# A change to a kernel

A Trainium2 kernel in raw Bass. Each change is traced through the code before it is run; then its result is given, and at the end why.

## The inputs

From the reference program:

~~~python
D_MODEL = 2048
BATCH = 1
SEQ = 256
DEPTH = 1
N_ATTN_HEADS = 8
HEAD_DIM = 128
ATTN_WIDTH = N_ATTN_HEADS * HEAD_DIM
POOL_WIDTH = D_MODEL - ATTN_WIDTH
POOL_WINDOWS = (2, 4, 8, 16)
N_POOL_GROUPS = len(POOL_WINDOWS)
POOL_GROUP_DIM = POOL_WIDTH // N_POOL_GROUPS
MIX_WIDTH = ATTN_WIDTH + POOL_WIDTH
IN_PROJ_WIDTH = 3 * ATTN_WIDTH + POOL_WIDTH
MOBA_BLOCK = 256
MOBA_TOPK = 3
Q_CHUNK = 32
ROT_DIM = HEAD_DIM // 4
ROPE_THETA = 500000.0
D_FF = 5632
EPS = 1e-6
NEG_INF = -1e30
MAX_POS_OFFSET = 1024
kernel_name = "hymba_moba_pool_macaron_layer"
_drawn_inputs = setup_inputs
def setup_inputs(seed: int = 0) -> dict:
    key = jax.random.key(seed)
    ks = jax.random.split(key, 20)
    f32 = jnp.float32
    def normal(k, shape, fan_in):
        return jax.random.normal(k, shape, f32) * (fan_in ** -0.5)
    def gain(k, shape):
        return 1.0 + 0.02 * jax.random.normal(k, shape, f32)
    x = jax.random.normal(ks[0], (BATCH, SEQ, D_MODEL), f32)
    offsets = jax.random.randint(ks[1], (BATCH, 1), 0, MAX_POS_OFFSET, dtype=jnp.int32)
    positions = (jnp.arange(SEQ, dtype=jnp.int32)[None, :] + offsets).astype(jnp.int32)
    return {
        "x": x,
        "positions": positions,
        "norm_ffn1": gain(ks[2], (DEPTH, D_MODEL)),
        "w1_gate": normal(ks[3], (DEPTH, D_MODEL, D_FF), D_MODEL),
        "w1_up": normal(ks[4], (DEPTH, D_MODEL, D_FF), D_MODEL),
        "w1_down": normal(ks[5], (DEPTH, D_FF, D_MODEL), D_FF),
        "norm_mix": gain(ks[6], (DEPTH, D_MODEL)),
        "w_in": normal(ks[7], (DEPTH, D_MODEL, IN_PROJ_WIDTH), D_MODEL),
        "pool_w": normal(ks[8], (DEPTH, N_POOL_GROUPS, POOL_GROUP_DIM, POOL_GROUP_DIM), POOL_GROUP_DIM),
        "pool_scale": 1.0 + 0.1 * jax.random.normal(ks[9], (DEPTH, POOL_WIDTH), f32),
        "w_out": normal(ks[10], (DEPTH, MIX_WIDTH, D_MODEL), MIX_WIDTH),
        "norm_ffn2": gain(ks[11], (DEPTH, D_MODEL)),
        "w2_gate": normal(ks[12], (DEPTH, D_MODEL, D_FF), D_MODEL),
        "w2_up": normal(ks[13], (DEPTH, D_MODEL, D_FF), D_MODEL),
        "w2_down": normal(ks[14], (DEPTH, D_FF, D_MODEL), D_FF),
        "norm_final": gain(ks[15], (D_MODEL,)),
    }
def setup_inputs(seed=0):
    import zlib
    import numpy as np
    out = dict(_drawn_inputs(seed))
    spreads = {}
    factors = {'norm_ffn1': 6.471, 'norm_mix': 5.027, 'norm_ffn2': 8.0, 'norm_final': 2.747}
    for name, (base, spread) in spreads.items():
        noise = np.random.default_rng([zlib.crc32(name.encode()), seed]).standard_normal(out[name].shape)
        drawn = base * np.exp(spread * noise) if base else spread * noise
        out[name] = __import__('jax').numpy.asarray(drawn.astype(out[name].dtype))
    for name, factor in factors.items():
        out[name] = (out[name] * factor).astype(out[name].dtype)
    return out
~~~

## The kernel

This version passes the check below. Parts that the changes do not touch are left out, as marked.

~~~python
from contextlib import ExitStack
import numpy as np
import concourse.bass as bass
from concourse import mybir
F32 = mybir.dt.float32
F32R = mybir.dt.float32r
I32 = mybir.dt.int32
ALU = mybir.AluOpType
ACT = mybir.ActivationFunctionType
AX_X = mybir.AxisListType.X
P = 128
D = 2048
S = 256
FF = 5632
HEADS = 8
HD = 128
AW = HEADS * HD
WINDOWS = (2, 4, 8, 16)
GROUPS = len(WINDOWS)
ROT = HD // 4
THETA = 500000.0
EPS = 1e-6
MASKED = -1e30
SCALE = HD ** -0.5
KT = D // P
FT = FF // P
SB = 4
QCOLS = SB * P
GATE_SBS = FF // QCOLS
PIECE_K = 2
SB_PIECES = KT // PIECE_K
DOWN_PAIRS = KT // 2
DOWN_COLS = 2 * P
DOWN_CHUNKS = [(11 * a + b, n) for a in range(4) for b, n in ((0, 6), (6, 5))]
DOWN_PIECES = [(11 * a + b, n) for a in range(4) for b, n in ((0, 3), (3, 3), (6, 3), (9, 2))]
PAIR_PIECES = len(DOWN_PIECES)
RAW_SLOTS = 4
SPLIT_SLOTS = 4
TURN = 2 * RAW_SLOTS
PIECE = PIECE_K * QCOLS
FFN_TURNS = (2 * GATE_SBS * SB_PIECES + DOWN_PAIRS * PAIR_PIECES) // TURN
GATE_TURNS = 2 * GATE_SBS * SB_PIECES // TURN
MID_TURNS = 12
Q0, K0, Q1, K1, V0, V1, U0, U1, W0 = range(0, 72, 8)
MID_PIECES = MID_TURNS * TURN
HEAD_STEP = 3
SCORES_AT, TURN_AT, VALUES_AT = 36, 39, 43
POOL_HI_AT, POOL_LO_AT = 67, 68
W0_ORDER = (0, 1, 3, 2)
TWO_PI = 2 * np.pi
PI_A = 6.28125
PI_B = float(np.float32(np.round((TWO_PI - PI_A) * 2.0 ** 20) / 2.0 ** 20))
PI_C = float(np.float32(TWO_PI - PI_A - PI_B))
ROUND_MAGIC = 1.5 * 2.0 ** 23
PI_32 = float(np.nextafter(np.float32(np.pi), np.float32(0)))
def layer_kernel(nc, x, positions, norm_ffn1, w1_gate, w1_up, w1_down, norm_mix, w_in, pool_w,
                 pool_scale, w_out, norm_ffn2, w2_gate, w2_up, w2_down, norm_final,
                 c_ident, c_mask, c_ratio, c_freq, out):
    with ExitStack() as ctx:
        place = [(nc.sbuf_base + 31) // 32 * 32]
        def at(name, shape, dt, offset=None):
            size = 4
            for n in shape[1:]:
                size *= n
            if offset is None:
                offset = place[0]
                place[0] += (size + 31) // 32 * 32
            return nc.alloc_sbuf_tensor_at(name, shape, dt, offset=offset)
        xT = at("xT", [P, KT, S], F32)
# ... lines 70 to 72 left out
        h_at = place[0]
        h = at("h", [P, FT, 2 * S], F32R)
        h32 = at("h32", [P, FT, 2 * S], F32, h_at)
        raw = at("raw", [P, RAW_SLOTS, 2 * PIECE], F32)
# ... lines 77 to 82 left out
        ident = at("ident", [P, P], F32)
        gains = at("gains", [P, 4 * KT + 8], F32)
# ... lines 85 to 87 left out
        rows = at("rows", [P, 2, D], F32, h_at)
# ... lines 89 to 107 left out
        negmax = at("negmax", [P, 2, 2], F32)
        rowsum = at("rowsum", [P, 2, 2], F32)
        rowinv = at("rowinv", [P, 2, 2], F32)
        freq = at("freq", [ROT, 2], F32)
        assert place[0] <= h_at + FT * 2 * S * 4, place[0] - h_at
        place[0] = end
        gain_rows = at("gain_rows", [4 * KT + 8, P], F32, h_at + 16384)
        banks = ctx.enter_context(nc.psum_tensor("banks", [P, 8, 512], F32))
        def sem(name):
            return ctx.enter_context(nc.semaphore(name))
        const_landed = sem("const_landed")
        x_landed = [sem(f"x_landed{j}") for j in range(4)]
        mixconst_landed = sem("mixconst_landed")
        raw_landed = [sem(f"raw_landed{j}") for j in range(RAW_SLOTS)]
        hi_ready = sem("hi_ready")
        lo_ready = sem("lo_ready")
        piece_used = sem("piece_used")
        ones_ready = sem("ones_ready")
        gains_turned = sem("gains_turned")
        gains_ready = sem("gains_ready")
        x_turned = sem("x_turned")
        quad_read = sem("quad_read")
        x_updated = sem("x_updated")
        act_hi_ready = sem("act_hi_ready")
        act_ready = sem("act_ready")
        half_copied = sem("half_copied")
        gate_scaled = sem("gate_scaled")
        silu_ready = sem("silu_ready")
# ... lines 136 to 172 left out
        attn_ready = sem("attn_ready")
        final_turned = sem("final_turned")
        row_scaled_act = sem("row_scaled_act")
        row_scaled_dve = sem("row_scaled_dve")
        out_stored = sem("out_stored")
        ffns = [
            dict(gate=w1_gate, up=w1_up, down=w1_down, turn=0, sb=0, upd=4, act=0),
            dict(gate=w2_gate, up=w2_up, down=w2_down, turn=FFN_TURNS + MID_TURNS,
                 sb=2 * GATE_SBS + DOWN_PAIRS + 10, upd=4 + DOWN_PAIRS + 4, act=2 * KT),
        ]
        MID_TURN = FFN_TURNS
        MID_SB = 2 * GATE_SBS + DOWN_PAIRS
        MID_UPD = 4 + DOWN_PAIRS
        END_TURN = 2 * FFN_TURNS + MID_TURNS
        FINAL_UPD = 4 + 2 * DOWN_PAIRS + 4
        gain_of = lambda norm, k: gains[:, norm * KT + k:norm * KT + k + 1]
        block = ctx.enter_context(nc.Block())
        @block.sync
        def _(sp):
            def load(dst, src, turn, c, wait=True):
                if wait:
                    sp.wait_ge(lo_ready, turn * TURN + 2 * c - 2 * RAW_SLOTS + 2)
                sp.dma_start(dst, src).then_inc(raw_landed[c % RAW_SLOTS], 16)
            def load_wide(w, kc, col, turn, c, wait=True):
                load(raw[:, c % RAW_SLOTS, :].rearrange("p (t n) -> p t n", n=QCOLS),
                     w[kc * 4 * P:(kc + 1) * 4 * P, bass.ds(col, QCOLS)]
                     .rearrange("(t p) n -> p t n", p=P), turn, c, wait)
            def load_gate_up(f, i, first):
                turn = f["turn"] + 2 * i
                for c in range(8):
                    load_wide(f["gate"] if c < 4 else f["up"], c % 4, i * QCOLS, turn, c,
                              not (first and c < RAW_SLOTS))
            def load_down_two(f, i):
                turn = f["turn"] + GATE_TURNS + 4 * i
                for c in range(16):
                    k, n = DOWN_CHUNKS[c % 8]
                    load(raw[:, c % RAW_SLOTS, 0:n * DOWN_COLS]
                         .rearrange("p (t n) -> p t n", n=DOWN_COLS),
                         f["down"][k * P:(k + n) * P,
                                   bass.ds(i * 2 * DOWN_COLS + (c // 8) * DOWN_COLS, DOWN_COLS)]
                         .rearrange("(t p) n -> p t n", p=P), turn, c)
            for f in ffns:
                load_gate_up(f, 0, f["turn"] == 0)
                with sp.Fori(1, GATE_SBS) as i:
                    load_gate_up(f, i, False)
                with sp.Fori(0, DOWN_PAIRS // 2) as i:
                    load_down_two(f, i)
                if f["turn"] == 0:
                    for c in range(4 * MID_TURNS):
                        sb, kc = c // 4, c % 4
                        if c < 32:
                            col = (0, AW, QCOLS, AW + QCOLS, 2 * AW, 2 * AW + QCOLS,
                                   3 * AW + QCOLS, 3 * AW)[sb]
                            load_wide(w_in, kc, col, MID_TURN, c)
                        else:
                            load_wide(w_out, W0_ORDER[kc], (sb - 8) * QCOLS, MID_TURN, c)
            for j in range(4):
                sp.wait_ge(row_scaled_act, j + 1)
                sp.wait_ge(row_scaled_dve, j + 1)
                sp.dma_start(out[:, j * 512:(j + 1) * 512].rearrange("(t p) n -> p t n", p=P),
                             rows[:, :, j * 512:(j + 1) * 512]).then_inc(out_stored, 16)
            sp.wait_ge(out_stored, 4 * 16)
        @block.tensor
        def _(pe):
            def multiply(turn, p, bank, tiles, k_first, width, operand, last_tile):
                s = p % SPLIT_SLOTS
                pe.wait_ge(lo_ready, turn * TURN + p + 1)
                for b in range(width // P):
                    for j, k in enumerate(tiles):
# ... lines 242 to 245 left out
                        mm = pe.matmul(banks[:, bank + b, 0:S], w_lo[:, s, w],
                                       operand[:, k, 0:S], start=False, stop=last,
                                       skip_group_check=True)
                mm.then_inc(piece_used, 1)
            def multiply_sb(turn, p, quad, operand=None, act_from=None):
                n = p % SB_PIECES
                if act_from is not None:
                    pe.wait_ge(act_ready, act_from + PIECE_K * (n + 1))
                multiply(turn, p, 4 * quad, (PIECE_K * n, PIECE_K * n + 1), 0, QCOLS,
                         act if operand is None else operand, KT - 1)
            def sum_squares(norm, cols):
                pe.wait_ge(squares_taken, 8 * (norm + 1))
                pe.wait_ge(ones_ready, 1)
                b = 4
                if norm < 3:
                    for half in range(2):
                        mm = pe.matmul(banks[:, b, 0:S], ones[:, :],
                                       square_sum[:, half * S:(half + 1) * S],
                                       start=half == 0, stop=half == 1)
                if cols:
                    for t in range(2):
                        for half in range(2):
                            mm = pe.matmul(banks[:, b, S + t:S + t + 1],
                                           square_sum[:, half * S + t * P:half * S + (t + 1) * P],
                                           ones[:, 0:1], start=half == 0, stop=half == 1)
                mm.then_inc(sumsq_ready, 1)
            def gate_up(f, i, first):
                turn, m = f["turn"] + 2 * i, f["sb"] + 2 * i
                if f["turn"] or not first:
                    pe.wait_ge(quad_read, m - 1)
                for p in range(8):
                    multiply_sb(turn, p, 0, act_from=f["act"] if first else None)
                if first:
                    if f["turn"]:
                        pe.wait_ge(quad_read, m)
                    sum_squares(0 if f["turn"] == 0 else 2, False)
                    pe.wait_ge(meansq_ready, 1 if f["turn"] == 0 else 3)
                else:
                    pe.wait_ge(quad_read, m)
                for p in range(8, 16):
                    multiply_sb(turn, p, 1)
            def down_two(f, i):
                turn, m = f["turn"] + GATE_TURNS + 4 * i, f["sb"] + 2 * GATE_SBS + 2 * i
                hs = 0 if f["turn"] == 0 else GATE_SBS
                for p in range(2 * PAIR_PIECES):
                    quad = p // PAIR_PIECES
                    if p % PAIR_PIECES == 0:
                        pe.wait_ge(quad_read, m + quad - 1)
                    k, n = DOWN_PIECES[p % PAIR_PIECES]
                    if quad == 0:
                        pe.wait_ge(h_ready, hs + (k + n - 1) // SB + 1)
                    multiply(turn, p, 4 * quad, range(k, k + n), 0, DOWN_COLS, h, FT - 1)
            def multiply_rows(p, vb):
                n, s = p % SB_PIECES, p % SPLIT_SLOTS
                pe.wait_ge(lo_ready, MID_TURN * TURN + p + 1)
                for t in range(2):
                    bank = banks[:, 2 - 2 * vb + t, :]
                    hi, lo = slice(t * P, (t + 1) * P), slice(S + t * P, S + (t + 1) * P)
                    for j in range(PIECE_K):
# ... lines 305 to 308 left out
                        mm = pe.matmul(bank, act[:, k, hi], w_lo[:, s, w], start=False,
                                       stop=k == KT - 1)
                mm.then_inc(piece_used, 1)
            def head_scores(hd):
                if hd == 0:
                    pe.wait_ge(quad_read, MID_SB + 4)
                pe.wait_ge(qk_ready, 2 if hd < 4 else 4)
                if hd >= 2:
                    pe.wait_ge(scores_masked, hd - 1)
                for t in range(2):
                    mm = pe.matmul(banks[:, 4 + hd % 2, t * S:(t + 1) * S],
                                   qk[:, hd, t * P:(t + 1) * P], qk[:, HEADS + hd, :],
                                   start=True, stop=True)
                mm.then_inc(scores_ready, 1)
            def head_turn(hd):
                pe.wait_ge(probs_ready, hd + 1)
                if hd >= 1:
                    pe.wait_ge(probsT_ready, hd)
                for j, (q, k) in enumerate(((0, 0), (1, 0), (1, 1))):
                    mm = pe.transpose(banks[:, 6, j * P:(j + 1) * P],
                                      probs[:, hd % 2, q * S + k * P:q * S + (k + 1) * P],
                                      ident[:, :])
                mm.then_inc(probs_turned, 1)
            def head_values(hd):
                pe.wait_ge(probsT_ready, hd + 1)
                pe.wait_ge(v_ready, 2 if hd < 4 else 4)
                if hd >= 1:
                    pe.wait_ge(attn_ready, hd)
                d = slice(hd * HD, (hd + 1) * HD)
                pe.matmul(banks[:, 7, 0:S], v[:, 0, d], probsT[:, hd % 2, 0:S],
                          start=True, stop=False, skip_group_check=True)
                pe.matmul(banks[:, 7, P:S], v[:, 1, d], probsT[:, hd % 2, S:S + P],
                          start=False, stop=True, skip_group_check=True).then_inc(values_ready, 1)
            def mix_groups(gs, done, n):
                pe.wait_ge(done, n)
                pe.wait_ge(attn_ready, HEADS)
                if gs[0] == 0:
                    pe.wait_ge(pool_mix_ready, 4)
                for g in gs:
                    for db in range(2):
                        for c in range(2):
                            mm = pe.matmul(banks[:, 4 + 2 * (g % 2) + db, 0:S],
                                           pool_w_sb[:, g, c, db * P:(db + 1) * P],
                                           u[:, 2 * g + c, :], start=c == 0, stop=c == 1)
                        mm.then_inc(pool_mixed, 1)
            def middle():
                for p in range(MID_PIECES):
# ... lines 356 to 374 left out
                    else:
                        sb, n = (p - W0) // 8, p % 8
                        if n == 0:
                            pe.wait_ge(quad_read, MID_SB + 6 if sb == 0 else MID_SB + 5 + sb)
                        k = 4 * W0_ORDER[n // 2] + PIECE_K * (n % 2)
                        if sb == 0:
# ... lines 381 to 389 left out
                    if (p - VALUES_AT) % HEAD_STEP == 0 and 0 <= (p - VALUES_AT) // HEAD_STEP < HEADS:
                        head_values((p - VALUES_AT) // HEAD_STEP)
                    if p == POOL_HI_AT:
                        mix_groups((2, 3), pooled_hi_groups, 2)
                    if p == POOL_LO_AT:
                        mix_groups((0, 1), pooled_lo_groups, 2)
            pe.wait_ge(const_landed, 16 * 6)
            pe.transpose(banks[:, 7, 0:4 * KT + 8], gain_rows[:, :],
                         ident[0:4 * KT + 8, 0:4 * KT + 8]).then_inc(gains_turned, 1)
            pe.wait_ge(gains_ready, 1)
            for j in range(4):
                pe.wait_ge(x_landed[j], 16)
                for k in range(4 * j, 4 * j + 4):
                    for t in range(2):
                        mm = pe.transpose(banks[:, k // 2, (k % 2) * S + t * P:(k % 2) * S + (t + 1) * P],
                                          rows[:, t, k * P:(k + 1) * P], ident[:, :])
                mm.then_inc(x_turned, 1)
            pe.wait_ge(x_updated, 4)
            for f in ffns:
                gate_up(f, 0, True)
                with pe.Fori(1, GATE_SBS) as i:
                    gate_up(f, i, False)
                with pe.Fori(0, DOWN_PAIRS // 2) as i:
                    down_two(f, i)
                if f["turn"] == 0:
                    middle()
            pe.wait_ge(quad_read, ffns[1]["sb"] + 2 * GATE_SBS + DOWN_PAIRS)
            sum_squares(3, True)
            for j in range(4):
                pe.wait_ge(act_hi_ready, 3 * KT + 4 * j + 4)
                if j == 0:
                    pe.wait_ge(meansq_ready, 4)
                for t in range(2):
                    for k in range(4):
                        mm = pe.transpose(banks[:, 4 * t + j, k * P:(k + 1) * P],
                                          act32[:, 4 * j + k, t * P:(t + 1) * P], ident[:, :])
                mm.then_inc(final_turned, 1)
        @block.scalar
        def _(act_e):
            def round_piece(turn, p, n, width, fresh=False):
                s = p % SPLIT_SLOTS
                if p % 2 == 0:
                    act_e.wait_ge(raw_landed[(p // 2) % RAW_SLOTS], (turn + p // TURN + 1) * 16)
                if not (fresh and p < SPLIT_SLOTS):
                    act_e.wait_ge(piece_used, turn * TURN + p - SPLIT_SLOTS + 1)
                off, n = piece_span(p, n, width)
                act_e.activation(w_hi[:, s, 0:n], raw[:, (p // 2) % RAW_SLOTS, off:off + n],
                                 ACT.Copy).then_inc(hi_ready, 1)
            def copy_half(quad, tiles, dst, count):
                act_e.wait_ge(piece_used, count)
                act_e.activation(dst, banks[:, 4 * quad:4 * quad + tiles, S:2 * S],
                                 ACT.Copy).then_inc(half_copied, 1)
            def feed(norm, k, n, upd):
                act_e.wait_ge(x_updated, upd)
                for j in range(n):
                    if norm < 3:
                        act_e.activation(act[:, bass.ds(k + j, 1), 0:S], xT[:, bass.ds(k + j, 1), :],
                                         ACT.Copy, scale=gains[:, bass.ds(k + norm * KT + j, 1)])\
                             .then_inc(act_hi_ready, 1)
                    else:
                        act_e.activation(act32[:, bass.ds(k + j, 1), 0:S], xT[:, bass.ds(k + j, 1), :],
                                         ACT.Copy, scale=gains[:, bass.ds(k + norm * KT + j, 1)])\
                             .then_inc(act_hi_ready, 1)
            def square(k, done=None):
                if done is not None:
                    act_e.wait_ge(squares_taken, done)
                act_e.activation(squares[:, :].rearrange("p (a q) -> p a q", a=2),
                                 xT[:, bass.ds(k, 2), :], ACT.Square).then_inc(squares_ready, 1)
            def square_roots(norm):
                act_e.wait_ge(meansq_ready, norm + 1)
                if norm in COL_NORMS:
                    ins = act_e.activation(col_tmp[:, 0, :], r_col[:, :], ACT.Sqrt)
                if norm in ROW_NORMS:
                    ins = act_e.activation(squares[:, 0:S], r_row[:, :], ACT.Sqrt)
                ins.then_inc(roots_ready, 1)
            def gate_up(f, i, first):
                turn, m = f["turn"] + 2 * i, f["sb"] + 2 * i
                fi = (0 if f["turn"] == 0 else GATE_SBS) + i
                fresh = first and f["turn"] == 0
                for p in range(16):
                    if p == 14:
                        act_e.wait_ge(gate_scaled, fi + 1)
                    round_piece(turn, p, PIECE_K, QCOLS, fresh)
                    if fresh and p < 8 and p % 2 == 1:
                        j = p // 2
                        feed(0, 4 * j, 4, j + 1)
                        square(4 * j, 2 * j if j else None)
                        square(4 * j + 2, 2 * j + 1)
                    if first and f["turn"] and p in (3, 5):
                        w_update(3, p)
                    if not first and p == 3:
                        copy_half(1, SB, h32[:, bass.ds(SB * i - SB, SB), S:2 * S], turn * TURN)
                    if not first and p == 5:
                        round_h(SB * i - SB, fi)
                    if p == 11:
                        copy_half(0, SB, h32[:, bass.ds(SB * i, SB), 0:S], (turn + 1) * TURN)
                    if first and p == 11:
                        square_roots(0 if fresh else 2)
                    if p == 14:
                        silu(SB * i)
            def silu(k):
                act_e.activation(h32[:, bass.ds(k, SB), 0:S], h32[:, bass.ds(k, SB), 0:S],
                                 ACT.Silu).then_inc(silu_ready, 1)
            def round_h(k, n):
                act_e.wait_ge(product_ready, n)
                act_e.activation(h[:, bass.ds(k, SB), 0:S], h32[:, bass.ds(k, SB), S:2 * S],
                                 ACT.Copy).then_inc(h_hi_ready, 1)
            def pair_update(f, k, pair, count, step):
                norm = 1 if f["turn"] == 0 else 3
                if step == 0:
# ... lines 500 to 524 left out
            def w_update(sb, p):
                k = SB * sb
                if p == 3:
                    act_e.wait_ge(piece_used, MID_TURN * TURN + W0 + 8 * (sb + 1))
                    act_e.activation(act32[:, k:k + SB, S:2 * S],
                                     banks[:, 4 * (sb % 2):4 * (sb % 2) + SB, S:2 * S],
                                     ACT.Copy).then_inc(half_copied, 1)
                else:
                    feed(2, k, SB, MID_UPD + sb + 1)
                    square(k, 16 + 2 * sb)
                    square(k + 2, 16 + 2 * sb + 1)
            def middle():
                for p in range(MID_PIECES):
# ... lines 538 to 583 left out
                    if (p - TURN_AT - 4) % HEAD_STEP == 0 and 0 <= hd < HEADS:
# ... lines 585 to 587 left out
                        act_e.activation(probsT[:, hd % 2, :], banks[:, 6, 0:3 * P],
                                         ACT.Copy).then_inc(probsT_ready, 1)
                    hd = (p - VALUES_AT - 4) // HEAD_STEP
                    if (p - VALUES_AT - 4) % HEAD_STEP == 0 and 0 <= hd < HEADS:
                        act_e.wait_ge(values_ready, hd + 1)
                        act_e.activation(h[:, hd, 0:S], banks[:, 7, 0:S],
                                         ACT.Copy).then_inc(attn_hi_ready, 1)
                    if p in (POOL_HI_AT + 4, POOL_LO_AT + 4):
                        gs = (2, 3) if p == POOL_HI_AT + 4 else (0, 1)
# ... lines 597 to 599 left out
                                act_e.activation(h[:, HEADS + 2 * g + db, 0:S],
                                                 banks[:, 4 + 2 * (g % 2) + db, 0:S], ACT.Copy,
                                                 scale=gains[:, 4 * KT + 2 * g + db:4 * KT + 2 * g + db + 1])\
                                     .then_inc(pool_mix_hi, 1)
                    if p >= W0 + 8 and p % 8 in (3, 5):
                        w_update((p - W0) // 8 - 1, p % 8)
            act_e.dma_start(ident[:, :], c_ident).then_inc(const_landed, 16)
            for n, g in enumerate((norm_ffn1, norm_mix, norm_ffn2)):
                act_e.dma_start(gain_rows[n * KT:(n + 1) * KT, :],
                                g.rearrange("l (k p) -> (l k) p", p=P)).then_inc(const_landed, 16)
            act_e.dma_start(gain_rows[3 * KT:4 * KT, :],
                            norm_final.rearrange("(k p) -> k p", p=P)).then_inc(const_landed, 16)
            act_e.dma_start(gain_rows[4 * KT:4 * KT + 8, :],
                            pool_scale.rearrange("l (k p) -> (l k) p", p=P)).then_inc(const_landed, 16)
            for j in range(4):
                act_e.dma_start(rows[:, :, j * 512:(j + 1) * 512],
                                x[:, j * 512:(j + 1) * 512].rearrange("(t p) n -> p t n", p=P))\
                     .then_inc(x_landed[j], 16)
            act_e.wait_ge(gains_ready, 1)
            for f in ffns:
                gate_up(f, 0, True)
                with act_e.Fori(1, GATE_SBS) as i:
                    gate_up(f, i, False)
                down_two(f, 0, True)
                with act_e.Fori(1, DOWN_PAIRS // 2) as i:
# ... lines 625 to 632 left out
            for j in range(4):
                act_e.wait_ge(final_turned, j + 1)
                act_e.activation(rows[:, 0, j * 512:(j + 1) * 512], banks[:, j, :], ACT.Copy,
                                 scale=r_col[:, 0:1]).then_inc(row_scaled_act, 1)
        @block.vector
        def _(dve):
            def split_piece(turn, p, n, width):
                s = p % SPLIT_SLOTS
                dve.wait_ge(hi_ready, turn * TURN + p + 1)
                off, n = piece_span(p, n, width)
                dve.tensor_tensor(w_lo[:, s, 0:n], raw[:, (p // 2) % RAW_SLOTS, off:off + n],
                                  w_hi[:, s, 0:n].bitcast(F32), ALU.subtract)\
                   .then_inc(lo_ready, 1)
            def feed(norm, k, n, count):
                for j in range(n):
                    dve.wait_ge(act_hi_ready, count + j + 1)
                    dve.scalar_tensor_tensor(
                        act[:, bass.ds(k + j, 1), S:2 * S], xT[:, bass.ds(k + j, 1), :],
                        gains[:, bass.ds(k + norm * KT + j, 1)],
                        act[:, bass.ds(k + j, 1), 0:S].bitcast(F32),
                        ALU.mult, ALU.subtract).then_inc(act_ready, 1)
            def mean_square(norm):
                dve.wait_ge(sumsq_ready, norm + 1)
                if norm in COL_NORMS:
                    ins = dve.tensor_scalar(r_col[:, :], banks[:, 4, S:S + 2], 1.0 / D, EPS,
                                            ALU.mult, ALU.add)
                if norm in ROW_NORMS:
                    ins = dve.tensor_scalar(r_row[:, :], banks[:, 4, 0:S], 1.0 / D, EPS,
                                            ALU.mult, ALU.add)
                ins.then_inc(meansq_ready, 1)
            newton_steps = [0]
            def inverse_root(norm):
                def step(ins):
                    newton_steps[0] += 1
                    ins.then_inc(newton_step, 1)
                    dve.wait_ge(newton_step, newton_steps[0])
# ... lines 669 to 681 left out
            def across(row, n):
                return row.unsqueeze(1).to_broadcast([row.shape[0], n, S])
            def add_half(quad, dst, m, half):
                dve.wait_ge(half_copied, half)
                dve.tensor_tensor(dst, banks[:, 4 * quad:4 * quad + SB, 0:S], dst,
                                  ALU.add).then_inc(quad_read, 1)
                dve.wait_ge(quad_read, m)
            def gate_up(f, i, first):
                turn, m = f["turn"] + 2 * i, f["sb"] + 2 * i
                fi = (0 if f["turn"] == 0 else GATE_SBS) + i
                fresh = first and f["turn"] == 0
                norm = 0 if f["turn"] == 0 else 2
                for p in range(16):
                    split_piece(turn, p, PIECE_K, QCOLS)
                    if fresh and p in (1, 3, 5, 7):
                        feed(0, 4 * (p // 2), 4, 4 * (p // 2))
                    if first and f["turn"] and p in (3, 6):
                        w_update(3, p)
                    if not first and p == 3:
                        product(i, f, m)
                    if not first and p == 6:
                        split_h(SB * i - SB, fi)
                    if first and p == 10:
                        mean_square(norm)
                    if p == 11:
                        add_half(0, h32[:, bass.ds(SB * i, SB), 0:S], m + 1, m + 1)
                    if p == 12:
                        if first:
                            inverse_root(norm)
                        g = h32[:, bass.ds(SB * i, SB), 0:S]
                        dve.tensor_tensor(g, g, across(r_row[:, :], SB),
                                          ALU.mult).then_inc(gate_scaled, 1)
            def product(i, f, m):
                fi = (0 if f["turn"] == 0 else GATE_SBS) + i
                k = SB * i - SB
                up = h32[:, bass.ds(k, SB), S:2 * S]
                add_half(1, up, m, m)
                dve.tensor_tensor(up, up, across(r_row[:, :], SB), ALU.mult).then_inc(up_scaled, 1)
                dve.wait_ge(up_scaled, fi)
                dve.wait_ge(silu_ready, fi)
                dve.tensor_tensor(up, up, h32[:, bass.ds(k, SB), 0:S],
                                  ALU.mult).then_inc(product_ready, 1)
            def split_h(k, n):
                dve.wait_ge(h_hi_ready, n)
                dve.tensor_tensor(h[:, bass.ds(k, SB), S:2 * S], h32[:, bass.ds(k, SB), S:2 * S],
                                  h[:, bass.ds(k, SB), 0:S].bitcast(F32),
                                  ALU.subtract).then_inc(h_ready, 1)
            def update(quad, tiles, k, weight, m):
                dve.wait_ge(half_copied, m)
                xs = xT[:, bass.ds(k, tiles), :]
                dve.scalar_tensor_tensor(xs, banks[:, 4 * quad:4 * quad + tiles, 0:S], weight, xs,
                                         ALU.mult, ALU.add).then_inc(quad_read, 1)
                dve.wait_ge(quad_read, m)
                dve.tensor_tensor(xs, xs, act32[:, bass.ds(k, tiles), S:2 * S],
                                  ALU.add).then_inc(x_updated, 1)
            def pair_update(f, k, pair, quad, step):
                if step == 0:
                    update(quad, 2, k, 0.5, f["sb"] + 2 * GATE_SBS + pair + 1)
                elif f["turn"] == 0:
                    feed(1, k, 2, KT + k)
            def down_two(f, i, first):
                turn = f["turn"] + GATE_TURNS + 4 * i
                for p in range(2 * PAIR_PIECES):
                    split_piece(turn, p, DOWN_PIECES[p % PAIR_PIECES][1], DOWN_COLS)
                    if first and p == 3:
                        product(GATE_SBS, f, f["sb"] + 2 * GATE_SBS)
                    if first and p == 6:
                        split_h(FT - SB, (1 if f["turn"] == 0 else 2) * GATE_SBS)
                    if not first and p in (3, 6):
                        pair_update(f, 4 * i - 2, 2 * i - 1, 1, p == 6)
                    if p in (19, 22):
                        pair_update(f, 4 * i, 2 * i, 0, p == 22)
            def w_update(sb, p):
                if p == 3:
                    update(sb % 2, SB, SB * sb, 1.0, MID_SB + 6 + sb + 1)
                else:
                    feed(2, SB * sb, SB, 2 * KT + SB * sb)
# ... lines 759 to 761 left out
                def step(ins):
                    n[0] += 1
                    ins.then_inc(trig_step, 1)
                    dve.wait_ge(trig_step, n[0])
# ... lines 766 to 807 left out
                def step(ins):
                    n[0] += 1
                    ins.then_inc(window_step, 1)
                    dve.wait_ge(window_step, n[0])
# ... lines 812 to 826 left out
            def middle():
                for p in range(MID_PIECES):
# ... lines 829 to 878 left out
                    if (p - VALUES_AT - 5) % HEAD_STEP == 0 and 0 <= hd < HEADS:
                        dve.wait_ge(attn_hi_ready, hd + 1)
                        dve.tensor_tensor(h[:, hd, S:2 * S], banks[:, 7, 0:S],
                                          h[:, hd, 0:S].bitcast(F32),
                                          ALU.subtract).then_inc(attn_ready, 1)
                    if p in (POOL_HI_AT + 4, POOL_LO_AT + 4):
                        gs = (2, 3) if p == POOL_HI_AT + 4 else (0, 1)
                        for j, g in enumerate(gs):
                            for db in range(2):
                                k = HEADS + 2 * g + db
                                dve.wait_ge(pool_mix_hi, (4 if gs[0] == 0 else 0) + 2 * j + db + 1)
                                dve.scalar_tensor_tensor(
                                    h[:, k, S:2 * S], banks[:, 4 + 2 * (g % 2) + db, 0:S],
                                    gains[:, 4 * KT + 2 * g + db:4 * KT + 2 * g + db + 1],
                                    h[:, k, 0:S].bitcast(F32), ALU.mult,
                                    ALU.subtract).then_inc(pool_mix_ready, 1)
                    if p >= W0 + 8 and p % 8 in (3, 6):
                        w_update((p - W0) // 8 - 1, p % 8)
            dve.memset(ones[:, :], 1.0).then_inc(ones_ready, 1)
            dve.wait_ge(gains_turned, 1)
            dve.tensor_copy(gains[:, :], banks[:, 7, 0:4 * KT + 8]).then_inc(gains_ready, 1)
            for j in range(4):
                dve.wait_ge(x_turned, j + 1)
                dve.tensor_copy(xT[:, 4 * j:4 * j + 4, :].rearrange("p (b k) q -> p b (k q)", b=2),
                                banks[:, 2 * j:2 * j + 2, :]).then_inc(x_updated, 1)
            for f in ffns:
                gate_up(f, 0, True)
                with dve.Fori(1, GATE_SBS) as i:
                    gate_up(f, i, False)
                down_two(f, 0, True)
                with dve.Fori(1, DOWN_PAIRS // 2) as i:
# ... lines 910 to 915 left out
            for j in range(4):
                dve.wait_ge(final_turned, j + 1)
                dve.tensor_scalar(rows[:, 1, j * 512:(j + 1) * 512], banks[:, 4 + j, :],
                                  r_col[:, 1:2], None, ALU.mult).then_inc(row_scaled_dve, 1)
        @block.gpsimd
        def _(pool):
            def sum_squares(norm):
                for n in range(8):
                    pool.wait_ge(squares_ready, 8 * norm + n + 1)
                    if n == 0:
                        if norm:
                            pool.wait_ge(sumsq_ready, norm)
                        pool.tensor_copy(square_sum[:, :], squares[:, :]).then_inc(squares_taken, 1)
                    else:
                        pool.wait_ge(squares_taken, 8 * norm + n)
                        pool.tensor_tensor(square_sum[:, :], square_sum[:, :], squares[:, :],
                                           ALU.add).then_inc(squares_taken, 1)
            def far_windows():
                n = [0]
                def step(ins):
                    n[0] += 1
                    ins.then_inc(pool_step, 1)
                    pool.wait_ge(pool_step, n[0])
                for g in (3, 2):
                    own = u[:, 2 * g:2 * g + 2, :]
                    cur = own
                    for j in range(g + 1):
                        d = 2 ** j
                        nxt = window[:, j % 2, :, :]
                        pool.tensor_copy(nxt[:, :, 0:d], cur[:, :, 0:d])
                        step(pool.tensor_tensor(nxt[:, :, d:S], cur[:, :, d:S], cur[:, :, 0:S - d],
                                                ALU.add))
                        cur = nxt
                    step(pool.tensor_tensor(cur[:, :, 0:16], cur[:, :, 0:16],
                                            ratio[:, g, :].unsqueeze(1).to_broadcast([P, 2, 16]),
                                            ALU.mult))
                    step(pool.tensor_scalar(cur, cur, 1.0 / WINDOWS[g], None, ALU.mult))
                    pool.tensor_tensor(own, cur, own, ALU.subtract).then_inc(pooled_hi_groups, 1)
            for norm in range(4):
                sum_squares(norm)
                if norm == 1:
                    pool.wait_ge(qk_ready, 4)
                    pool.wait_ge(u_ready, 1)
                    far_windows()
TRIG_STEPS = 10
ROW_NORMS = (0, 1, 2)
COL_NORMS = (1, 3)
QK_TILES = (0, HEADS, SB, HEADS + SB)
def piece_span(p, n, width):
    first = (n if n * width == PIECE or n == 3 else 3) * width
    return (first if p % 2 else 0), n * width
_INS = ["x", "positions", "norm_ffn1", "w1_gate", "w1_up", "w1_down", "norm_mix", "w_in", "pool_w",
        "pool_scale", "w_out", "norm_ffn2", "w2_gate", "w2_up", "w2_down", "norm_final"]
_DROP_LEAD = {"x", "w1_gate", "w1_up", "w1_down", "w_in", "pool_w", "w_out", "w2_gate", "w2_up",
# ... lines 970 to 985 left out
def build(nc, args):
    layer_kernel(nc, **args)
def kernel(**inputs):
# ... lines 989 to 995 left out
    for name, a in named.items():
        arrays[f"in_{name}"] = a
        ap = nc.dram_tensor(f"in_{name}", a.shape, _mybir.dt.from_np(a.dtype),
                            kind="ExternalInput").ap()
        args[name] = ap[0] if name in _DROP_LEAD else ap
    o = nc.dram_tensor("out_0", (1, S, D), _mybir.dt.float32, kind="ExternalOutput").ap()
# ... lines 1002 to 1006 left out
~~~

## The check

Each version is built for the chip and then run in the instruction-level simulator with its race detector on. The run must end, and the outputs must be finite and agree with the reference within bounds. A version can fail by a data race, a semaphore race, a deadlock, NaN or inf, wrong values, a read of memory that it has not written, or a refusal by the build. The simulator fills memory that was never written with NaN and refuses most reads of bytes that still belong to an earlier tile. The race detector takes semaphore waits and drains, with what follows from them, as order. Queue order serves between TensorE's matmuls and transposes, except in the row-tile case below; on another engine it does not order a compute instruction's write after an earlier compute instruction's read, whatever the distance. It also counts as data races, when nothing orders them, two engines on one PSUM bank and 32-partition quadrant, reads included; two matmuls from different row tiles of one tiling mode into one bank and quadrant; and two Pool instructions in which different Q7 cores both read or both write the same 16 partitions, the cores being counted from each operand's start partition. A wait on an engine's compute instruction covers its earlier compute instructions. Most reads of SBUF or PSUM bytes last written under another tensor's name are refused, padding included.

## Change 1, to the kernel above

~~~diff
--- before.py
+++ after.py
@@ -111,11 +111,14 @@
         freq = at("freq", [ROT, 2], F32)
         assert place[0] <= h_at + FT * 2 * S * 4, place[0] - h_at
         place[0] = end
-        gain_rows = at("gain_rows", [4 * KT + 8, P], F32, h_at + 16384)
+        gain_rows = at("gain_rows", [3 * KT + 8, P], F32, h_at + 16384)
+        first_gain_rows = at("first_gain_rows", [KT, P], F32, h_at + 16384 + 4 * P)
         banks = ctx.enter_context(nc.psum_tensor("banks", [P, 8, 512], F32))
         def sem(name):
             return ctx.enter_context(nc.semaphore(name))
+        first_const_landed = sem("first_const_landed")
         const_landed = sem("const_landed")
+        first_half_landed = sem("first_half_landed")
         x_landed = [sem(f"x_landed{j}") for j in range(4)]
         mixconst_landed = sem("mixconst_landed")
         raw_landed = [sem(f"raw_landed{j}") for j in range(RAW_SLOTS)]
@@ -185,7 +188,8 @@
         MID_UPD = 4 + DOWN_PAIRS
         END_TURN = 2 * FFN_TURNS + MID_TURNS
         FINAL_UPD = 4 + 2 * DOWN_PAIRS + 4
-        gain_of = lambda norm, k: gains[:, norm * KT + k:norm * KT + k + 1]
+        x_bank = lambda j: 4 + 2 * (j % 2)
+        turned_x = lambda k: banks[:, x_bank(k // 4) + k % 4 // 2, k % 2 * S:(k % 2 + 1) * S]
         block = ctx.enter_context(nc.Block())
         @block.sync
         def _(sp):
@@ -211,8 +215,32 @@
                          f["down"][k * P:(k + n) * P,
                                    bass.ds(i * 2 * DOWN_COLS + (c // 8) * DOWN_COLS, DOWN_COLS)]
                          .rearrange("(t p) n -> p t n", p=P), turn, c)
+            def load_start():
+                def x_chunk(j):
+                    sp.dma_start(rows[:, :, j * 512:(j + 1) * 512],
+                                 x[:, j * 512:(j + 1) * 512].rearrange("(t p) n -> p t n", p=P))\
+                      .then_inc(x_landed[j], 16)
+                def first_half(half, done):
+                    sp.dma_start(raw[:, 0, half * PIECE:(half + 1) * PIECE]
+                                 .rearrange("p (t n) -> p t n", n=QCOLS),
+                                 w1_gate[2 * half * P:2 * (half + 1) * P, 0:QCOLS]
+                                 .rearrange("(t p) n -> p t n", p=P)).then_inc(done, 16)
+                x_chunk(0)
+                first_half(0, first_half_landed)
+                x_chunk(1)
+                first_half(1, raw_landed[0])
+                x_chunk(2)
+                load_wide(w1_gate, 1, 0, 0, 1, False)
+                x_chunk(3)
+                load_wide(w1_gate, 2, 0, 0, 2, False)
+                load_wide(w1_gate, 3, 0, 0, 3, False)
+                for c in range(4, 8):
+                    load_wide(w1_up, c % 4, 0, 0, c)
             for f in ffns:
-                load_gate_up(f, 0, f["turn"] == 0)
+                if f["turn"] == 0:
+                    load_start()
+                else:
+                    load_gate_up(f, 0, False)
                 with sp.Fori(1, GATE_SBS) as i:
                     load_gate_up(f, i, False)
                 with sp.Fori(0, DOWN_PAIRS // 2) as i:
@@ -269,16 +297,33 @@
                                            square_sum[:, half * S + t * P:half * S + (t + 1) * P],
                                            ones[:, 0:1], start=half == 0, stop=half == 1)
                 mm.then_inc(sumsq_ready, 1)
+            def turn_x(j):
+                pe.wait_ge(x_landed[j], 16)
+                if j >= 2:
+                    pe.wait_ge(x_updated, j - 1)
+                for i in range(4):
+                    for t in range(2):
+                        mm = pe.transpose(banks[:, x_bank(j) + i // 2,
+                                                (i % 2) * S + t * P:(i % 2) * S + (t + 1) * P],
+                                          rows[:, t, (4 * j + i) * P:(4 * j + i + 1) * P], ident[:, :])
+                mm.then_inc(x_turned, 1)
             def gate_up(f, i, first):
                 turn, m = f["turn"] + 2 * i, f["sb"] + 2 * i
                 if f["turn"] or not first:
                     pe.wait_ge(quad_read, m - 1)
                 for p in range(8):
+                    if first and f["turn"] == 0 and p in (2, 4):
+                        turn_x(p // 2 + 1)
                     multiply_sb(turn, p, 0, act_from=f["act"] if first else None)
                 if first:
                     if f["turn"]:
                         pe.wait_ge(quad_read, m)
                     sum_squares(0 if f["turn"] == 0 else 2, False)
+                    if f["turn"] == 0:
+                        pe.wait_ge(const_landed, 16 * 4)
+                        pe.transpose(banks[:, 5, 0:3 * KT + 8], gain_rows[:, :],
+                                     ident[0:3 * KT + 8, 0:3 * KT + 8]).then_inc(gains_turned, 1)
+                        pe.wait_ge(gains_ready, 2)
                     pe.wait_ge(meansq_ready, 1 if f["turn"] == 0 else 3)
                 else:
                     pe.wait_ge(quad_read, m)
@@ -393,18 +438,12 @@
                         mix_groups((2, 3), pooled_hi_groups, 2)
                     if p == POOL_LO_AT:
                         mix_groups((0, 1), pooled_lo_groups, 2)
-            pe.wait_ge(const_landed, 16 * 6)
-            pe.transpose(banks[:, 7, 0:4 * KT + 8], gain_rows[:, :],
-                         ident[0:4 * KT + 8, 0:4 * KT + 8]).then_inc(gains_turned, 1)
+            pe.wait_ge(first_const_landed, 16 * 2)
+            pe.transpose(banks[:, 7, 0:KT], first_gain_rows[:, :],
+                         ident[0:KT, 0:KT]).then_inc(gains_turned, 1)
+            turn_x(0)
             pe.wait_ge(gains_ready, 1)
-            for j in range(4):
-                pe.wait_ge(x_landed[j], 16)
-                for k in range(4 * j, 4 * j + 4):
-                    for t in range(2):
-                        mm = pe.transpose(banks[:, k // 2, (k % 2) * S + t * P:(k % 2) * S + (t + 1) * P],
-                                          rows[:, t, k * P:(k + 1) * P], ident[:, :])
-                mm.then_inc(x_turned, 1)
-            pe.wait_ge(x_updated, 4)
+            turn_x(1)
             for f in ffns:
                 gate_up(f, 0, True)
                 with pe.Fori(1, GATE_SBS) as i:
@@ -428,7 +467,9 @@
         def _(act_e):
             def round_piece(turn, p, n, width, fresh=False):
                 s = p % SPLIT_SLOTS
-                if p % 2 == 0:
+                if fresh and p == 0:
+                    act_e.wait_ge(first_half_landed, 16)
+                elif p % 2 == 0 or (fresh and p == 1):
                     act_e.wait_ge(raw_landed[(p // 2) % RAW_SLOTS], (turn + p // TURN + 1) * 16)
                 if not (fresh and p < SPLIT_SLOTS):
                     act_e.wait_ge(piece_used, turn * TURN + p - SPLIT_SLOTS + 1)
@@ -470,9 +511,16 @@
                     if p == 14:
                         act_e.wait_ge(gate_scaled, fi + 1)
                     round_piece(turn, p, PIECE_K, QCOLS, fresh)
-                    if fresh and p < 8 and p % 2 == 1:
-                        j = p // 2
-                        feed(0, 4 * j, 4, j + 1)
+                    if fresh and p < 8:
+                        if p == 0:
+                            act_e.wait_ge(gains_ready, 1)
+                        act_e.wait_ge(x_turned, p // 2 + 1)
+                        for k in (2 * p, 2 * p + 1):
+                            act_e.activation(act[:, k, 0:S], turned_x(k), ACT.Copy,
+                                             scale=gains[:, k:k + 1]).then_inc(act_hi_ready, 1)
+                    if fresh and p in (3, 5, 7, 9):
+                        j = (p - 3) // 2
+                        act_e.wait_ge(x_updated, j + 1)
                         square(4 * j, 2 * j if j else None)
                         square(4 * j + 2, 2 * j + 1)
                     if first and f["turn"] and p in (3, 5):
@@ -603,19 +651,16 @@
                                      .then_inc(pool_mix_hi, 1)
                     if p >= W0 + 8 and p % 8 in (3, 5):
                         w_update((p - W0) // 8 - 1, p % 8)
-            act_e.dma_start(ident[:, :], c_ident).then_inc(const_landed, 16)
-            for n, g in enumerate((norm_ffn1, norm_mix, norm_ffn2)):
+            act_e.dma_start(ident[:, :], c_ident).then_inc(first_const_landed, 16)
+            act_e.dma_start(first_gain_rows[:, :], norm_ffn1.rearrange("l (k p) -> (l k) p", p=P))\
+                 .then_inc(first_const_landed, 16)
+            for n, g in enumerate((norm_mix, norm_ffn2)):
                 act_e.dma_start(gain_rows[n * KT:(n + 1) * KT, :],
                                 g.rearrange("l (k p) -> (l k) p", p=P)).then_inc(const_landed, 16)
-            act_e.dma_start(gain_rows[3 * KT:4 * KT, :],
+            act_e.dma_start(gain_rows[2 * KT:3 * KT, :],
                             norm_final.rearrange("(k p) -> k p", p=P)).then_inc(const_landed, 16)
-            act_e.dma_start(gain_rows[4 * KT:4 * KT + 8, :],
+            act_e.dma_start(gain_rows[3 * KT:3 * KT + 8, :],
                             pool_scale.rearrange("l (k p) -> (l k) p", p=P)).then_inc(const_landed, 16)
-            for j in range(4):
-                act_e.dma_start(rows[:, :, j * 512:(j + 1) * 512],
-                                x[:, j * 512:(j + 1) * 512].rearrange("(t p) n -> p t n", p=P))\
-                     .then_inc(x_landed[j], 16)
-            act_e.wait_ge(gains_ready, 1)
             for f in ffns:
                 gate_up(f, 0, True)
                 with act_e.Fori(1, GATE_SBS) as i:
@@ -693,8 +738,22 @@
                 norm = 0 if f["turn"] == 0 else 2
                 for p in range(16):
                     split_piece(turn, p, PIECE_K, QCOLS)
+                    if fresh and p < 8:
+                        for k in (2 * p, 2 * p + 1):
+                            dve.wait_ge(act_hi_ready, k + 1)
+                            dve.scalar_tensor_tensor(
+                                act[:, k, S:2 * S], turned_x(k), gains[:, k:k + 1],
+                                act[:, k, 0:S].bitcast(F32), ALU.mult,
+                                ALU.subtract).then_inc(act_ready, 1)
                     if fresh and p in (1, 3, 5, 7):
-                        feed(0, 4 * (p // 2), 4, 4 * (p // 2))
+                        j = p // 2
+                        dve.tensor_copy(
+                            xT[:, 4 * j:4 * j + 4, :].rearrange("p (b k) q -> p b (k q)", b=2),
+                            banks[:, x_bank(j):x_bank(j) + 2, :]).then_inc(x_updated, 1)
+                    if fresh and p == 9:
+                        dve.wait_ge(gains_turned, 2)
+                        dve.tensor_copy(gains[:, KT:4 * KT + 8],
+                                        banks[:, 5, 0:3 * KT + 8]).then_inc(gains_ready, 1)
                     if first and f["turn"] and p in (3, 6):
                         w_update(3, p)
                     if not first and p == 3:
@@ -896,11 +955,7 @@
                         w_update((p - W0) // 8 - 1, p % 8)
             dve.memset(ones[:, :], 1.0).then_inc(ones_ready, 1)
             dve.wait_ge(gains_turned, 1)
-            dve.tensor_copy(gains[:, :], banks[:, 7, 0:4 * KT + 8]).then_inc(gains_ready, 1)
-            for j in range(4):
-                dve.wait_ge(x_turned, j + 1)
-                dve.tensor_copy(xT[:, 4 * j:4 * j + 4, :].rearrange("p (b k) q -> p b (k q)", b=2),
-                                banks[:, 2 * j:2 * j + 2, :]).then_inc(x_updated, 1)
+            dve.tensor_copy(gains[:, 0:KT], banks[:, 7, 0:KT]).then_inc(gains_ready, 1)
             for f in ffns:
                 gate_up(f, 0, True)
                 with dve.Fori(1, GATE_SBS) as i:
~~~

### Trace

**1. The diff, hunk by hunk.**
- Allocation: `gain_rows` shrinks to [56, 128]; new `first_gain_rows` [16, 128] at `h_at + 16896`; semaphores `first_const_landed`, `first_half_landed`.
- `gain_of` goes; `x_bank(j)` gives 4, 6, 4, 6; `turned_x(k)` is bank `x_bank(k // 4) + k % 4 // 2`, 256 columns.
- Sync: `load_start` issues the x chunks and loads raw slot 0 in two halves.
- TensorE: `turn_x(j)` into banks 4-7; calls at p = 2, 4 of the first `gate_up`; a late gains transpose into bank 5; a prologue transpose into bank 7; `pe.wait_ge(x_updated, 4)` goes.
- ScalarE: new waits in `round_piece`; feeds read `turned_x(k)`; squares move to p = 3, 5, 7, 9; constant DMAs split over two semaphores.
- VectorE: feeds read `turned_x(k)`; `xT` copies at p = 1, 3, 5, 7; late gains copy at p = 9; the prologue copies `gains[:, 0:KT]` only.

**2. Space and names.** `rows` takes 2 × 2048 × 4 = 16384 bytes from `h_at`. `gain_rows` takes 16384 to 16896, `first_gain_rows` 16896 to 17408. All three are disjoint and DMA-written under their own names before the transposes read them. `h` takes 2048 bytes per tile, so `h32` tiles 0-7 overlay `rows` and tile 8 the gain rows. The first `h32` write is `copy_half(0, ...)` at p = 11, behind `piece_used >= 8`, which covers all four `turn_x`. Tile 8 is written at i = 2 behind `piece_used >= 40`, after the late transpose.

**3. DMA semaphores.** `first_const_landed` gets two DMAs and is awaited at 32; `const_landed` gets four and is awaited at 64. Both are full counts. `raw_landed[0]` reaches 16 from half 1, awaited at p = 1; half 0 (k-tiles 0, 1, offset 0 as `piece_span` gives) has its own semaphore. The c = 4 load waits `lo_ready >= 2`, so slot 0 is reused only after splits 0 and 1, and p = 8 awaits 32 as before. VectorE's read of half 0 inherits the order through `hi_ready`.

**4. Do the x transposes collide with earlier users of their banks?** `turn_x(0)` writes banks 4-5 while VectorE reads bank 7: different banks. `turn_x(1)` writes banks 6-7 behind `gains_ready >= 1`, which follows that read. `turn_x(2)` reuses banks 4-5 behind `x_updated >= 1`: the copy at VectorE p = 1 follows feeds 0-3, each behind `act_hi_ready`, so both readers are covered. `turn_x(3)` uses `x_updated >= 2` likewise. The gate matmuls stay in banks 0-3; their `start` flags lie in lines left out.

**5. Do the two feeds meet in one bank?** The Trainium skill, "PSUM — Partial Sum Buffer", states that any two engines on one bank and quadrant collide, read against read and disjoint columns included. Before the change both feeds read `xT` in SBUF. Now they read PSUM:

| p | k | bank | columns |
|---|---|---|---|
| 0 | 0, 1 | 4 | 0:256, 256:512 |
| 1 | 2, 3 | 5 | the same |
| 3 | 6, 7 | 7 | the same |
| 7 | 14, 15 | 7 | the same |

ScalarE issues k = 0 and k = 1 back to back, each with `.then_inc(act_hi_ready, 1)`. VectorE runs `dve.wait_ge(act_hi_ready, k + 1)`, so for k = 0 it waits for 1 and then reads `banks[:, 4, 0:256]`. That wait covers ScalarE's k = 0 read only. ScalarE's k = 1 read of `banks[:, 4, 256:512]` raises the count to 2.

**6. Does another wait close it?** VectorE's earlier waits are `gains_turned >= 1` and `hi_ready >= 1`; the latter comes from `round_piece` p = 0, issued before both feeds. In the other direction, ScalarE's waits before k = 1 are `first_half_landed`, `gains_ready >= 1` and `x_turned >= 1`, none raised by VectorE's feed. The two reads span all 128 partitions of bank 4 and are unordered. The timing also overlaps: ScalarE starts k = 1 as k = 0 completes, which is the event that releases VectorE. The same pair recurs at every p from 0 to 7.

**7. The `xT` copies.** The copy at p = 1 reads banks 4-5 after the wait `act_hi_ready >= 4`, which covers ScalarE's k = 0..3 and, through it, `x_turned >= 1`. ScalarE's next feeds are in banks 6-7. At p = 7 the count awaited is 16. Squares at p = 3, 5, 7, 9 wait `x_updated >= j + 1`, written under `xT` first.

**8. Bank 4 and the late gains.** `sum_squares(0)` writes bank 4 behind `squares_taken >= 8`, which follows square(14), itself behind `x_updated >= 4`; this replaces the removed wait and covers banks 4-7. The transpose into bank 5 follows in the queue, VectorE copies at p = 9 behind `gains_turned >= 2`, and `gains_ready >= 2` holds the up matmuls off banks 4-7. The 56 columns land at `gains[:, 16:72]` in the old order. Later readers of those gains sit in partly unprinted code, far behind `piece_used` waits that follow `gains_ready >= 2`.

**9. Is there a cycle?** `turn_x(2)` needs VectorE p = 1, which needs ScalarE p = 1 and `x_turned >= 1`: available. ScalarE p = 4 needs `piece_used >= 1` and `x_turned >= 3`; TensorE reaches `turn_x(2)` after pieces 0-1 (`act_ready >= 4`). `turn_x(3)` needs `x_updated >= 2`, from VectorE p = 3 and `x_turned >= 2`. ScalarE p = 9 needs `piece_used >= 6` and `x_updated >= 4`. VectorE p = 9 needs `hi_ready >= 10`, raised before the last squares, then `gains_turned >= 2`, which needs those squares and piece 7. `mean_square` at p = 10 needs `hi_ready >= 11`, hence `piece_used >= 7`. Every chain ends.

**10. Legality.** The new `scalar_tensor_tensor` has one PSUM tensor input, one SBUF tensor input and an SBUF pointer scalar, within the limit of one PSUM tensor input. The transposes are fp32 and fit one bank. `act` is declared in lines left out.

**11. Weighing.** Space, counts, progress and bank reuse close in steps 2-4 and 7-10. The fault of steps 5-6 holds on every schedule, since no wait links the two reads, and it arises at p = 0 of the first `gate_up`. The run is expected to stop on a PSUM bank conflict in bank 4 between ScalarE's read of `turned_x(1)` and VectorE's read of `turned_x(0)`.

Verdict before the run: it fails with a data race (chance of passing: 4 in 100).

### Result

The version failed with a data race.

~~~text
PsumBankConflict: PSUM bank conflict (core 0): DVE READ(banks) and the earlier Activation READ(banks) both use PSUM bank 4, partitions 0-31, and nothing orders them: the earlier instruction is Activation instruction #9 and engine DVE is only synchronized with Activation instructions through #8.
Prior Instruction I-4651 : ACT Activation out=[dt.float32r@act_50_set+512:[[8192, 128], [1, 256]]] in=[dt.float32@banks_set+2304:[[4096, 128], [1, 256]], 0, dt.float32@gains_62_set+1:[[72, 128], [1, 1]], 0] func=ActivationFunctionType.Copy  update:S[act_hi_ready]++1
Current Instruction I-6207 : DVE TensorScalarPtr wait:S[act_hi_ready]>=1 out=[dt.float32r@act_50_set+256:[[8192, 128], [1, 256]]] in=[dt.float32@banks_set+2048:[[4096, 128], [1, 256]], dt.float32@gains_62_set:[[72, 128], [1, 1]], dt.float32@act_50_set:[[8192, 128], [1, 256]]] op0=AluOpType.mult reverse0=False op1=AluOpType.subtract reverse1=False apply_transpose=False is_tensor_scalar_addr=False is_scalar_tensor_tensor=True is_tensor_tensor_scan=False negate_second_output=False  update:S[act_ready]++1
~~~

## Trying a fix

Step 5 found it. Activation instruction #9 is ScalarE's k = 1 read at byte 2304 of bank 4; DVE's k = 0 read at 2048 waits only `act_hi_ready >= 1`, so is synchronized through #8. A repair must count both ScalarE reads before either DVE read.

~~~diff
--- before.py
+++ after.py
@@ -740,6 +740,6 @@
                     split_piece(turn, p, PIECE_K, QCOLS)
                     if fresh and p < 8:
+                        dve.wait_ge(act_hi_ready, 2 * p + 2)
                         for k in (2 * p, 2 * p + 1):
-                            dve.wait_ge(act_hi_ready, k + 1)
                             dve.scalar_tensor_tensor(
                                 act[:, k, S:2 * S], turned_x(k), gains[:, k:k + 1],
~~~

Both tiles of piece p lie in one bank, and ScalarE's feeds return to it only at p + 4, for p = 0 to 3, behind `x_turned` and the `x_updated` that follows VectorE's copy. So all eight pairs are ordered. ScalarE issues both feeds before any wait on VectorE's result, so the larger count adds no cycle; the last is 16. The remaining risk is a fault hidden behind this first stop, in the late gains path or in left-out lines; the recount finds none. Chance of passing: 88 in 100.

The patched version passed the check.

The run confirms that the awaited counts 2, 4, …, 16 order both ScalarE reads before VectorE's in each bank, and no further fault showed; the patched version was not run on a chip. The patch cures the fault, giving up only overlap within a bank, which the rule forbids.

"At byte 2304" is false: 2304 and 2048 are fp32 element offsets. "A repair must count both" is too strong: separate banks would serve. "Before any wait on VectorE's result" overlooks `gains_ready >= 1` at p = 0 and waits such as `piece_used` at later p; none of them needs VectorE's feed of the same piece, so the larger count still adds no cycle.

## Why change 1 failed

The rule is in the Trainium skill, "PSUM — Partial Sum Buffer": two engines on one bank and quadrant collide, even read against read and on disjoint columns. Before the change the same per-tile wait in `feed` was safe, because both engines read `xT` in SBUF.

A chip could be harmed too: where the reads overlap, that page reports a `PSUM_COLLISION` error, status 1004, and mostly wrong data for the readers (not run for this kernel).

The trace in hindsight. Steps 5 and 6 decided it. Step 6's remark that the timing overlaps is not established: the message reports missing order, not overlap, and VectorE runs `split_piece` for p = 0, itself released by `hi_ready >= 1`, before its first feed, so `act_hi_ready` need not be what releases it.

The message shows `act` as float32r and the build accepted the new operands, which settles step 10's open point. Steps 2, 4, 8 and 10 rested in part on left-out lines: other tensors placed over `h`, the `start` flags, later readers of the gains, the declaration of `act`. The recurrence at p = 1 to 7 in step 6 follows from the code, but no run reported it, since the failing run stopped at p = 0. The patched version keeps the space, counts, bank reuse and late gains path of steps 2 to 4 and 7 to 9, and its pass agrees with them, though no run tested one of them alone.

To carry over. When a change moves the source of two engines' reads from SBUF into PSUM, compute the bank of every slice and check that each of the other engine's accesses to that bank and quadrant is ordered before or after the read, not only the access it depends on.
